# Two-layer conditioned token mixer with pooling, Fourier, attention and gated output

A Trainium2 kernel in Tile, and a series of changes to it. Each change is traced through the code, then its result is given.

The kernel runs two layers over 512 tokens, 256 main and 256 context, with width 2048 in 16 slices of 128; most products use a high and a low float32r part and three matmuls. Startup walks ten groups of slices: `ada_part` matmuls and transposes give a group's modulation, `make_h` writes its `h0` slices, and `work` issues queued projection matmuls between the pieces on a PE stream kept in code order by `tc.manual_schedule`. Chunk 1 (slices below `KS`) and three gates (slices below `KG`) are summed early in `first` and `gfirst`, copied to `part` and `gpart`, and followed by `accs` and `early` in the same PSUM tags. `part` and `gpart` reuse the slots A1 and A0 of the input tiles `x0_1` and `x0_0`. Tracked reads and writes order the engines, and the slot counts of each tag decide which tile may start.

## The inputs

The reference program's inputs, by name, type and shape:

~~~text
x: float32 [1, 256, 2048]
c: float32 [1, 2048]
ctx: float32 [1, 256, 2048]
c_ctx: float32 [2048]
ada_w: float32 [2, 2048, 6144]
ada_b: float32 [2, 6144]
norm_g: float32 [2, 2048]
w_in: float32 [2, 2048, 4608]
q_norm_g: float32 [2, 128]
k_norm_g: float32 [2, 128]
pool_w: float32 [2, 4, 128, 128]
pool_scale: float32 [2, 512]
fourier_w: float32 [2, 4, 128, 128]
w_out: float32 [2, 2048, 2048]
final_norm_g: float32 [2048]
~~~

## The kernel

This version passes the check below. Parts that the changes do not touch are left out, as marked.

~~~python
import math
from contextlib import ExitStack
import numpy as np
import concourse.bacc as bacc
import concourse.bass as bass
import concourse.tile as tile
from concourse import mybir
from concourse._compat import with_exitstack
from concourse.bass_utils import run_bass_kernel_spmd
F32 = mybir.dt.float32
F32R = mybir.dt.float32r
I32 = mybir.dt.int32
BF16 = mybir.dt.bfloat16
AF = mybir.ActivationFunctionType
ALU = mybir.AluOpType
AX = mybir.AxisListType
P = 128
D = 2048
KT = D // P
N = 256
C = 256
T = N + C
NH = 8
EPS = 1e-6
WINDOWS = (2, 4, 8, 16)
AHEAD = 400
ST = 4
KS = 8
ND = (0, 0, 1, 1, 1, 1, 1, 1, 1, 1)
KG = 4
NE = 3
DLOW = -60
LAG_K = 13.0
PFK, QK, Q0 = 2, 1, 1
RATE = 14
LOOK = 42
LATE = 40
WIDE = 3
TJ = 2
T2 = 11
LEAD = 3
LAG_S, LAG_T, LAG_E, LAG_Q = 4.3, 1.4, 5.6, 0.0
GROUPS = (1, 1, 2, 2, 2, 2, 2, 2, 1, 1)
LOW = -400
CHAIN = 200
PRE = 6
FILL = ((1.69, 1.5, 0.55, 1.43, 1.0), (0.04, 1.61, 0.01, 0.66, 0))
VB, VG, VF, VS, VC, VW = 0, 96, 128, 144, 152, 184
# ... lines 49 to 72 left out
):
    nc = tc.nc
    V, S, G, PE = nc.vector, nc.scalar, nc.gpsimd, nc.tensor
    const = ctx.enter_context(tc.tile_pool(name="const", bufs=1))
    hp = ctx.enter_context(tc.tile_pool(name="hp", bufs=1))
    ap_ = ctx.enter_context(tc.tile_pool(name="ap", bufs=1))
    wp = ctx.enter_context(tc.tile_pool(name="wp", bufs=3))
    t2p = ctx.enter_context(tc.tile_pool(name="t2p", bufs=T2))
    sp = ctx.enter_context(tc.tile_pool(name="sp", bufs=4))
    mm = ctx.enter_context(tc.tile_pool(name="mm", bufs=4, space=bass.MemoryType.PSUM))
    sm = ctx.enter_context(tc.tile_pool(name="sm", bufs=4, space=bass.MemoryType.PSUM))
    late = {"f4": ctx.enter_context(tc.tile_pool(name="f4p", bufs=4))}
    count = [0]
    def name(s):
        count[0] += 1
        return f"{s}_{count[0]}"
    def t2(s, shape=(P, 512), dt=F32):
        return t2p.tile(list(shape), dt, tag="t2", name=name(s))
    def mmt():
        return mm.tile([P, 512], F32, tag="mm", name=name("mm"))
    def smt():
        return sm.tile([P, 512], F32, tag="sm", name=name("sm"))
    vt = const.tile([P, VW], F32, name="vt")
    nc.sync.dma_start(vt, vec)
    abq = const.tile([P, 2, 2, KT, 2], F32, name="abq")
    xk = [ap_.tile([P, 4, T], F32, tag=f"A{g}", name=f"x0_{g}") for g in range(4)]
    def load_x(g, n):
        for j in range(0, 4, n):
            nc.sync.dma_start(xk[g][:, j : j + n], xT[:, 4 * g + j : 4 * g + j + n])
    idt = const.tile([P, P], F32, name="idt")
    ones = const.tile([P, P], F32, name="ones")
    V.memset(ones, 1.0)
    epst = const.tile([P, 1], F32, name="epst")
    V.memset(epst, EPS)
    acc = const.tile([P, 64, 2, 2], F32, name="acc")
    V.memset(acc, 0.0)
    ab = [const.tile([P, 2, KT, 2], F32, name=f"ab{l}") for l in range(2)]
    gate = [const.tile([P, KT, 2], F32, name=f"gate{l}") for l in range(2)]
# ... lines 111 to 114 left out
    def silu(dst, src, tmp):
        S.activation(tmp, src, AF.Tanh, scale=0.5)
        V.tensor_scalar(tmp, tmp, 1.0, 0.5, op0=ALU.add, op1=ALU.mult)
        V.tensor_mul(dst, tmp, src)
    def split(src, hi, lo):
        i = S.copy(hi, src)
        V.tensor_sub(lo, src, hi.bitcast(F32))
        return i
    def wpiece(ap, shape):
        with tc.high_priority(offset=ahead[0]):
            raw = wp.tile(list(shape), F32, tag="raw", name=name("raw"))
            nc.sync.dma_start(raw, ap)
            hi = wp.tile(list(shape), F32R, tag="whi", name=name("whi"))
            lo = wp.tile(list(shape), F32R, tag="wlo", name=name("wlo"))
            pace[0] = split(raw, hi, lo)
        return hi, lo
    pace = [None]
    ahead = [0]
    def store_cb(cvk, tp):
        PE.transpose(tp, cvk, idt)
        crow = t2("crow", (32, P))
        S.copy(crow, tp)
        dp = ctx.enter_context(tc.tile_pool(name="dp", bufs=1, space=bass.MemoryType.DRAM))
        cd = dp.tile([32, P], F32, name="cd")
        late["store"] = lambda: nc.sync.dma_start(cd, crow)
        late["cd"] = cd.rearrange("(v k) p -> v (k p)", v=2)
        late["gd"] = dp.tile([KT, P], F32, name="gd")
    def ada_units():
# ... lines 143 to 150 left out
        for seg in segs:
            h = seg[0][1]
            with tc.high_priority(offset=LOW):
                cbt = rp.tile([P, 2, 1024], F32, tag="cbt", bufs=1, name=name("cbt"))
                for v in range(2 if seg[0][0] < 48 else 1):
                    nc.sync.dma_start(cbt[:, v], late["cd"][v, 1024 * h : 1024 * h + 1024].partition_broadcast(P))
            for u, _ in seg:
                with tc.high_priority(offset=LOW):
                    raw = rp.tile([P, 1024], F32, tag="araw", bufs=3, name=name("araw"))
                    d = nc.sync.dma_start(raw, adar[u, h])
                    tc.add_manual_dep(
                        d.ins, pace[0].ins.name, mybir.DependencyInfo(mybir.DependencyClass.Sync, mybir.DependencyReason.DATA)
                    )
                    for v in range(2 if u < 48 else 1):
                        junk = rp.tile([P, 1024], BF16, tag="ajunk", bufs=1, name=name("ajunk"))
# ... lines 166 to 172 left out
    def fill(n=1):
        owed[0] += n
        while owed[0] >= 1 and done[0] < 128:
            owed[0] -= 1
            if next(ada, None) is not None:
                done[0] += 1
    def fill_to(n):
        while done[0] < n:
            fill()
        owed[0] = 0.0
    def ada_cols(dst, u0, b0):
        n = KT
        V.tensor_reduce(dst, acc[:, u0 : u0 + n].rearrange("p u h v -> p u v h"), axis=AX.X, op=ALU.add)
        V.tensor_add(dst, dst, adab[:, b0 : b0 + n].unsqueeze(2).to_broadcast([P, n, 2]))
    def scale_cols(dst, l):
        V.tensor_scalar(dst, dst, 1.0, None, op0=ALU.add)
        V.tensor_mul(dst, dst, ng[:, l * KT : (l + 1) * KT].unsqueeze(2).to_broadcast([P, KT, 2]))
    def rstd_row(ss, r):
        S.activation(r, ss, AF.Sqrt, bias=epst, scale=1.0 / D)
        V.reciprocal(r, r)
        return r
    def rsqrt_small(ss, n, final):
        v = sp.tile([P, n], F32, tag="nv", name=name("nv"))
        V.tensor_scalar(v, ss, 1.0 / P, EPS, op0=ALU.mult, op1=ALU.add)
        y = sp.tile([P, n], F32, tag="ny", name=name("ny"))
        t = sp.tile([P, n], F32, tag="nt", name=name("nt"))
# ... lines 199 to 207 left out
    class H:
        def __init__(self, nt, tag, rot=0):
            self.both = [hp.tile([P, 2, nt], F32R, tag=f"h{(k + rot) % KT}", name=name(tag)) for k in range(KT)]
            self.hi = [t[:, 0] for t in self.both]
            self.lo = [t[:, 1] for t in self.both]
    def make_h(h, k, x, rstd, l, vs=(0, 1)):
        xn = x if vs == (1,) else t2("xn", (P, T))
        al = slice(vs[0] * N, vs[-1] * N + N)
        V.tensor_mul(xn[:, al], x[:, al], rstd[:, al])
        for v in vs:
            c = slice(v * N, v * N + N)
            a1, a0 = ab[l][:, 1, k, v : v + 1], ab[l][:, 0, k, v : v + 1]
            if l == 1:
                S.activation(xn[:, c], xn[:, c], AF.Identity, bias=a0, scale=a1)
            else:
                V.tensor_scalar(xn[:, c], xn[:, c], a1, a0, op0=ALU.mult, op1=ALU.add)
        split(xn[:, al], h.hi[k][:, al], h.lo[k][:, al])
    class Side:
        def __init__(self):
            self.q, self.t = [], 0.0
        def add(self, key, gen, delay, after=None):
            self.q.append([key, gen, self.t + delay, after])
        def step(self, e):
            try:
                cost, lag = next(e[1])
                self.t += cost
                e[2] = self.t + lag
            except StopIteration:
                self.q.remove(e)
        def tick(self, dt):
            self.t += dt
            for e in self.q[:WIDE]:
                if e[2] <= self.t and not any(o[0] == e[3] for o in self.q):
                    self.step(e)
                    return
        def finish(self, key):
            while any(e[0] == key for e in self.q):
                self.step(self.q[0])
    side = Side()
    def b_piece(h, accs, kk, hi, lo, ks=0):
        for tt, a in enumerate(accs):
            c = slice(tt * P, tt * P + P)
            for j in range(2):
                k = 2 * kk + j
                mm3(a, h.hi[k][:, c], h.lo[k][:, c], hi[:, j], lo[:, j], k == ks, k == KT - 1)
                side.tick(0.64)
    def b_chunk(l, ch, h, ntt, nfill, ks=0):
        accs = [mmt() for _ in range(ntt)]
        for kk in range(ks // 2, 8):
            hi, lo = wpiece(wb[l, ch, kk], (P, 2, 512))
            b_piece(h, accs, kk, hi, lo, ks)
            fill(nfill)
        return accs
# ... lines 261 to 277 left out
    def evac_tok(accs, ntt, ncol=512):
        hi, lo = pair8(ntt, (512,))
        with tc.high_priority(offset=AHEAD):
            for tt in range(ntt):
                split(accs[tt], hi[:, tt], lo[:, tt])
        return hi, lo
    def pair8(n, rest):
        q8 = late["q8"]
        if n == 4:
            return [q8.tile([P, n, *rest], F32R, tag="q8", name=name("q8")) for _ in range(2)]
        t = q8.tile([P, 2, n, *rest], F32R, tag="q8", name=name("q8"))
        return t[:, 0], t[:, 1]
    def mm3(o, ah, al, bh, bl, start=True, stop=True):
        PE.matmul(o, ah, bh, start=start, stop=False)
        PE.matmul(o, ah, bl, start=False, stop=False)
        PE.matmul(o, al, bh, start=False, stop=stop)
# ... lines 294 to 297 left out
        def second(g, zs):
            y = smt()
            PE.matmul(y[:, :nt], pwt[:, g], zs, start=True, stop=True)
            for s in range(nst):
                V.scalar_tensor_tensor(
                    mixed[2][:, g, off + s * N : off + s * N + N], y[:, s * N : s * N + N], psc[:, l * 4 + g : l * 4 + g + 1], it[:, g],
                    op0=ALU.mult, op1=ALU.mult,
                )
# ... lines 306 to 322 left out
    def f4(s, shape, dt=F32R):
        return late["f4"].tile(list(shape), dt, tag="f4", name=name(s))
    def fourier_loads(l):
        fwt = t2("fw", (P, 512))
        nc.sync.dma_start(fwt, fw[l])
        cct = t2("cct", (P, 2, P))
        nc.sync.dma_start(cct, cc)
        tabs.update(fw=(fwt, cct))
    def pool_tables(l):
        pwt = t2("pw", (P, 4, P))
        nc.sync.dma_start(pwt, pw[l])
        it = f4("icnt", (P, 4, N), F32)
        nc.sync.dma_start(it, icnt)
        br = []
        for g in range(4):
            bt = t2("band", (P, 2, N))
            nc.sync.dma_start(bt, band[g])
            if g % 2 == 0:
                b2 = f4("bandr", (P, 2, 2, N))
            br.append(b2[:, g % 2])
            S.copy(br[g], bt)
        tabs.update(p=(pwt, it, br))
    def fourier_tables(l):
# ... lines 346 to 348 left out
        dr = wp.tile([P, 2, N], F32, tag="raw", name=name("dft"))
# ... lines 350 to 395 left out
    def rope_tables(l):
# ... lines 397 to 400 left out
        gc = const.tile([P, 2, P], F32, tag="gc", name=name("gc"))
        V.tensor_copy(gc, gt[:, 0:4:2])
        tb_ = []
        for w in range(2):
            tb = const.tile([P, 2, 2, P], F32, tag=f"tab{w}", name=name("tab"))
# ... lines 406 to 410 left out
    def head_rstd(raws, nh, final):
        ss = sp.tile([P, len(raws), nh], F32, tag="ss", name=name("ss"))
        for i, (tt, r) in enumerate(raws):
            sq = t2("sq", (P, nh, P))
            S.activation(sq, r.rearrange("p (h d) -> p h d", d=P), AF.Square)
            V.tensor_reduce(ss[:, i], sq, axis=AX.X, op=ALU.add)
        return rsqrt_small(ss.rearrange("p a b -> p (a b)"), len(raws) * nh, final)
# ... lines 418 to 434 left out
    def evac_raw(accs):
        res = []
        with tc.high_priority(offset=AHEAD):
            for tt, a in enumerate(accs):
                r = t2("raw")
                S.copy(r, a)
                res.append((tt, r))
        return res
    def k_prep(kraw, kT):
# ... lines 444 to 449 left out
        for (tt, r), ko in zip(kraw, kos):
# ... lines 451 to 455 left out
            yield 0.21, 0.8
    def q_prep(qraw, qT, rq):
        rq.append(head_rstd(qraw, 4, P ** -0.5))
        for tt, r in qraw:
            qo = rope_one(tt, r, 4, 0)
            yield 0.0, 3.0 if tt == 0 else 1.0
            tp = smt()
            for hh in range(4):
                PE.transpose(tp[:, hh * P : hh * P + P], qo[:, hh], idt)
            c = slice(tt * P, tt * P + P)
            split(tp.rearrange("p (h n) -> p h n", h=4), qT[0][:, :, c], qT[1][:, :, c])
            yield 0.43, 0.0
    def attention(g, qt, qT, rq, kT, vv, mixed, off):
        rq = rq[0]
        kts = range(4) if qt < 2 else range(2, 4)
        k0, nk = kts[0] * P, len(kts) * P
        c = slice(qt * P, qt * P + P)
        ck = slice(k0, k0 + nk)
        cg = slice(g * P, g * P + P)
        ps = []
        nm = sp.tile([P, 3, 4], F32, tag="nm", name=name("nm"))
        for h in range(4):
            s = smt()
            mm3(s[:, :nk], qT[0][:, h, c], qT[1][:, h, c], kT[0][:, g, ck], kT[1][:, g, ck])
            V.tensor_reduce(nm[:, 0, h : h + 1], s[:, :nk], axis=AX.X, op=ALU.max, negate=True)
            V.tensor_mul(nm[:, 1, h : h + 1], nm[:, 0, h : h + 1], rq[:, 4 * qt + h : 4 * qt + h + 1])
            p = t2("p")
            S.activation(
                p[:, :nk], s[:, :nk], AF.Exp, bias=nm[:, 1, h : h + 1], scale=rq[:, 4 * qt + h : 4 * qt + h + 1],
                accum_out=nm[:, 2, h : h + 1],
            )
            V.reciprocal(nm[:, 2, h : h + 1], nm[:, 2, h : h + 1])
            S.activation(p[:, :nk], p[:, :nk], AF.Copy, scale=nm[:, 2, h : h + 1])
            ps.append(p)
            yield 0.64 * nk / T, LAG_S if h == 3 else LAG_Q
        o = smt()
        prev = None
        def pv(i, kt, ph, pl):
            mm3(o, vv[0][:, kt, cg], vv[1][:, kt, cg], ph, pl, i == 0, i == len(kts) - 1)
        for i, kt in enumerate(kts):
            tp = smt()
            for h in range(4):
                PE.transpose(tp[:, h * P : h * P + P], ps[h][:, i * P : i * P + P], idt)
            ph, pl = t2("pth", (P, 512), F32R), t2("ptl", (P, 512), F32R)
            split(tp, ph, pl)
            if prev:
                yield 0.43, 0.0
                pv(*prev)
                yield 0.64, LAG_T
            else:
                yield 0.43, LAG_T + 0.5
            prev = (i, kt, ph, pl)
        pv(*prev)
        S.copy(mixed[g][:, :, off + qt * P : off + qt * P + P], o.rearrange("p (h n) -> p h n", h=4))
        yield 0.64, 0.0
    def layer(l, h, xs, chunk0):
# ... lines 512 to 517 left out
        else:
            mixed = xs
        accs, early, part, gpart = chunk0()
        for g in (2, 3) if l == 0 else ():
            mixed[g] = ap_.tile([P, 4, T], F32, tag=f"A{g}", name=name("mix"))
        ahead[0] = AHEAD
        u = evac_tok(accs, ntt)
        eg = {m: gate_evac(a, nt) for m, a in early.items()}
        side.add("pool", pool_branch(l, u, mixed, off, nst), LAG_E)
        side.add("ft", fourier_tables(l), 0.0)
        if l == 1:
            side.finish("ss")
            mc = make_ctx()
            next(mc)
        def gated(m, th):
            mx = mixed[m // 4][:, m % 4, off : off + nt]
            V.scalar_tensor_tensor(mx, mx, 0.5, th, op0=ALU.mult, op1=ALU.mult)
        accs = b_chunk(l, 1, h, ntt, FILL[l][0], KS if l == 0 else 0)
        side.finish("pool")
        side.finish("ft")
        for m, th in eg.items():
            gated(m, th)
        if l == 0:
            with tc.high_priority(offset=AHEAD):
                for tt in range(ntt):
                    V.tensor_add(part[:, tt], part[:, tt], accs[tt])
            accs = [part[:, tt] for tt in range(ntt)]
        u = evac_tok(accs, ntt)
        if l == 0:
            mixed[1] = ap_.tile([P, 4, T], F32, tag="A1", name=name("mix"))
        if l == 1:
            list(mc)
        side.add("four", fourier_branch(l, u, mixed, off, nst), LAG_E)
        accs = b_chunk(l, 2, h, 4, FILL[l][1])
        side.finish("four")
        kT = f4("kh", (P, 2, T)), f4("kl", (P, 2, T))
        vv = f4("vh", (P, 4, 2 * P)), f4("vl", (P, 4, 2 * P))
        kraw = []
        with tc.high_priority(offset=AHEAD):
            for tt, a in enumerate(accs):
                r = t2("kraw", (P, 256))
                S.copy(r, a[:, 0:256])
                kraw.append((tt, r))
                split(a[:, 256:512], vv[0][:, tt], vv[1][:, tt])
        side.add("k", k_prep(kraw, kT), 0.0)
        if l == 0:
            for i in range(NE):
                m, gp = 8 + NE + i, gpart[:, i]
                a = a_tile(wg[l, m], h, list(range(KT)), nt, FILL[l][3], KG)
                with tc.high_priority(offset=AHEAD):
                    V.tensor_add(gp, gp, a)
                gated(m, gate_evac(gp, nt))
                eg[m] = None
            mixed[0] = ap_.tile([P, 4, T], F32, tag="A0", name=name("mix"))
        for g in range(2):
            accs = b_chunk(l, 3 + g, h, ntt, FILL[l][2])
            qraw = evac_raw(accs)
            if l == 0:
                side.finish("a0")
                qT = pair8(4, (T,))
            else:
                qT = [a.rearrange("p a (b n) -> p (a b) n", b=2) for a in pair8(2, (2 * N,))]
            rq = []
            side.add(f"q{g}", q_prep(qraw, qT, rq), LAG_E + (1.5 if l == 0 else 0.0), "k")
            for qt in range(ntt):
                side.add(f"a{g}", attention(g, qt, qT, rq, kT, vv, mixed, off), 0.0, f"q{g}")
        korder = list(range(8, 16)) + list(range(8))
        for m in korder:
            if m not in eg:
                th = gate_evac(a_tile(wg[l, m], h, list(range(KT)), nt, FILL[l][3]), nt)
                if m < 8:
                    side.finish(f"a{m // 4}")
                gated(m, th)
        m = H(nt, "m", 8)
        for k in korder:
            split(mixed[k // 4][:, k % 4, off : off + nt], m.hi[k], m.lo[k])
        if l == 0:
            xs = [None] * 4
            for g in (2, 3, 0, 1):
                xs[g] = ap_.tile([P, 4, T], F32, tag=f"A{g}", name=name("x1"))
# ... lines 598 to 603 left out
        rstd = const.tile([P, nt], F32, tag="rstd", name=name("rstd"))
        def finish(k, a, ss_):
            n0, n1 = ss_[0] * N, ss_[-1] * N + N
            for s in ss_:
                x = xs[k // 4][:, k % 4, s * N : s * N + N]
                V.scalar_tensor_tensor(x, a[:, s * N - n0 : s * N - n0 + N], gate[l][:, k, s : s + 1], x, op0=ALU.mult, op1=ALU.add)
            x = xs[k // 4][:, k % 4, n0:n1]
            sq = accv[:, n0:n1] if k == 0 else t2("sq", (P, nt))[:, n0:n1]
            S.activation(sq, x, AF.Square)
            if k == 1:
                dum = sp.tile([P, 1], F32, tag="dum", name=name("dum"))
# ... lines 615 to 617 left out
            elif k:
                def total():
                    ss = smt()[:, : n1 - n0]
                    PE.matmul(ss, ones, accv[:, n0:n1], start=True, stop=False)
                    PE.matmul(ss, ones, sq, start=False, stop=True)
                    rstd_row(ss, rstd[:, n0:n1])
                return total
        for k in range(KT - nst + 1):
# ... lines 626 to 631 left out
        for s in range(2):
            a = mmt()
            c = slice(s * N, s * N + N)
            for half, (hi, lo) in enumerate(ws):
                for j in range(8):
                    kk = korder[half * 8 + j]
                    mm3(a[:, :N], hi[:, j], lo[:, j], m.hi[kk][:, c], m.lo[kk][:, c], half + j == 0, half * 8 + j == 15)
                    if s == 1 and half == 0 and j == TJ:
                        late["between"](xs, rstd, total)
            total = finish(k, a, (s,))
        def later():
            yield 0.0, 3.0
            total()
            yield 0.4, 0.0
        side.add("ss", later(), 0.0)
        return xs, rstd
    def out_tok(xs, m, korder):
        q8, rp = late["q8"], late["rp"]
        res = [q8.tile([P, D], F32, tag="q8", name=name("res")) for _ in range(2)]
        grow = rp.tile([P, D], F32, tag="cbt", bufs=1, name="grow")
        frow = [rp.tile([P, 1024], F32, tag="araw", bufs=3, name=name("frow")) for _ in range(2)]
        for i, f in enumerate(frow):
            nc.sync.dma_start(f, fgr[0, 1024 * i : 1024 * i + 1024].partition_broadcast(P))
        gp = smt()
        gc = sp.tile([P, KT], F32, tag="gcol", bufs=1, name="gcol")
        V.tensor_copy(gc, gate[1][:, :, 0])
        PE.transpose(gp[:KT, :P], gc, idt)
        gr = t2("gr", (KT, P))
        S.copy(gr, gp[:KT, :P])
        nc.sync.dma_start(late["gd"], gr)
        nc.sync.dma_start(grow, late["gd"].rearrange("k p -> (k p)").partition_broadcast(P))
        dum = sp.tile([P, 1], F32, tag="dum", name=name("dum"))
        S.activation(dum, epst, AF.Sqrt)
        def turn():
            for g in range(4):
                for tt in range(2):
                    tp = smt()
                    for j in range(4):
                        PE.transpose(tp[:, j * P : j * P + P], xs[g][:, j, tt * P : tt * P + P], idt)
                    S.copy(res[tt][:, 512 * g : 512 * g + 512], tp)
                    yield 0.43, 1.0
        side.add("turn", turn(), 2.0)
        rt = [sp.tile([P, 2], F32, tag=f"rt{tt}", bufs=1, name=f"rt{tt}") for tt in range(2)]
        ss = [sp.tile([P, 4], F32, tag=f"ssq{tt}", bufs=1, name=f"ssq{tt}") for tt in range(2)]
        def rows(a, tt, kk, hi, lo):
            c = slice(tt * P, tt * P + P)
            for j in range(2):
                k = korder[2 * kk + j]
                mm3(a, m.hi[k][:, c], m.lo[k][:, c], hi[:, j], lo[:, j], 2 * kk + j == 0, 2 * kk + j == KT - 1)
                side.tick(0.64)
        def evac(a, ch, tt):
            c = slice(512 * ch, 512 * ch + 512)
# ... lines 684 to 689 left out
            if ch < 3:
                S.activation(sq, x, AF.Square, accum_out=ss[tt][:, ch : ch + 1])
                V.tensor_mul(x, x, f)
                if ch == 2:
                    r = rt[tt]
                    V.tensor_reduce(r[:, 0:1], ss[tt][:, :3], axis=AX.X, op=ALU.add)
                    V.tensor_scalar(r[:, 0:1], r[:, 0:1], 1.0 / D, EPS, op0=ALU.mult, op1=ALU.add)
                return
            r = rt[tt]
            V.scalar_tensor_tensor(sq, x, 1.0, x, op0=ALU.mult, op1=ALU.mult, accum_out=ss[tt][:, 3:4])
            S.activation(r[:, 1:2], ss[tt][:, 3:4], AF.Sqrt, bias=r[:, 0:1], scale=1.0 / D)
            V.reciprocal(r[:, 1:2], r[:, 1:2])
            for q in (0, 3, 1, 2):
                cq_ = slice(512 * q, 512 * q + 512)
# ... lines 704 to 711 left out
        for ch in range(3):
            accs = [mmt() for _ in range(2)]
            for kk in range(8):
                hi, lo = wpiece(wot[ch, kk], (P, 2, 512))
                for tt in range(2):
                    rows(accs[tt], tt, kk, hi, lo)
            if ch == 0:
                side.finish("turn")
            for tt in range(2):
                evac(accs[tt], ch, tt)
        accs = [mmt() for _ in range(2)]
        ws = []
        for i in range(8 + LEAD):
            if i < 8:
                if i % 5 < 2:
                    with tc.high_priority(offset=ahead[0]):
                        raw = wp.tile([P, 2, 512], F32, tag="raw", name=name("raw"))
                        nc.sync.dma_start(raw, wot[3, i])
                        hi, lo = f4("whi", (P, 2, 512)), f4("wlo", (P, 2, 512))
                        split(raw, hi, lo)
                    ws.append((hi, lo))
                else:
                    ws.append(wpiece(wot[3, i], (P, 2, 512)))
                rows(accs[0], 0, i, *ws[i])
            if i == 7:
# ... lines 737 to 740 left out
    def gate_evac(a, nt):
        with tc.high_priority(offset=AHEAD):
            th = t2("th", (P, nt))
            g = a[:, :nt]
            if nt == N:
                g = t2("gs", (P, N))
                S.copy(g, a[:, N:])
                V.tensor_add(g, g, a[:, :N])
            S.activation(th, g, AF.Tanh, scale=0.5)
            V.scalar_tensor_tensor(th, th, 1.0, g, op0=ALU.add, op1=ALU.mult)
        return th
    for g in range(4):
        load_x(g, 2 if g < 3 else 1)
    cq = [f4("cq", (P, 2, 512), F32) for _ in range(2)]
    h0 = H(T, "h")
    def startup():
        st = tc.tile_pool(name="st", bufs=ST)
        with st as st:
            cs = st.tile([P, KT, 32], F32, tag="cs", bufs=1, name="cs")
            V.memset(cs, 0.0)
            ctmp = st.tile([P, 2 * KT], F32, tag="ctmp", bufs=1, name="ctmp")
            cv = vt[:, VC : VC + 2 * KT]
            S.activation(ctmp, cv, AF.Tanh, scale=0.5)
            dum = sp.tile([P, 1], F32, tag="dum", name="dum0")
            root = S.activation(dum, ctmp[:, 0:1], AF.Sqrt, bias=epst, scale=0.0)
            V.tensor_scalar(ctmp, ctmp, 1.0, 0.5, op0=ALU.add, op1=ALU.mult)
            V.tensor_mul(cs[:, :, 0:2], ctmp.rearrange("p (k v) -> p k v", v=2), cv.rearrange("p (k v) -> p k v", v=2))
            cvk = st.tile([P, 2, KT], F32, tag="cvk", bufs=1, name="cvk")
            V.tensor_copy(cvk, cs[:, :, 0:2].rearrange("p k v -> p v k"))
            rstd = const.tile([P, T], F32, tag="rstd", name="rstd0")
            ss = [smt(), mmt()]
            def stats(g):
                q = [t2("sq") for _ in range(4)]
                for j in range(4):
                    x = xk[g][:, j]
                    if j == 3:
                        V.tensor_mul(q[j], x, x)
                    else:
                        i = S.activation(q[j], x, AF.Square)
                        if g == 0 and j == 0:
                            tc.add_manual_dep(
                                i.ins, root.ins.name, mybir.DependencyInfo(mybir.DependencyClass.NoSync, mybir.DependencyReason.DATA)
                            )
                    if j % 2:
                        V.tensor_add(q[j - 1], q[j - 1], q[j])
                pairs = [(o, c, j) for o, c in zip(ss, halves) for j in (0, 2)]
                for o, c, j in pairs if g == 3 else sorted(pairs, key=lambda e: e[2]):
                    PE.matmul(o[:, :N], ones, q[j][:, c], start=g == 0 and j == 0, stop=g == 3 and j == 2)
            halves = [slice(v * N, v * N + N) for v in range(2)]
            def norm():
                stats(3)
                for o, c in zip(ss, halves):
                    S.activation(rstd[:, c], o[:, :N], AF.Sqrt, bias=epst, scale=1.0 / D)
                for c in halves:
                    V.reciprocal(rstd[:, c], rstd[:, c])
                V.tensor_scalar(adab[:, KT : 2 * KT], adab[:, KT : 2 * KT], 1.0, None, op0=ALU.add)
            first = [mmt() for _ in range(4)]
            early = {}
            gfirst = [smt() for _ in range(NE)]
            accs = []
            part = ap_.tile([P, 4, T], F32, tag="A1", name="part")
            gpart = ap_.tile([P, 4, T], F32, tag="A0", name="gpart")
            backlog, jobs = [], []
            def rows(ready, ch, bs, k, i, b, s0, s1):
                for t, a in enumerate(bs):
                    c = slice(t * P, t * P + P)
                    for n_, (x_, w_) in enumerate(((h0.hi[k], b[0]), (h0.hi[k], b[1]), (h0.lo[k], b[0]))):
                        backlog.append((ready, a, x_[:, c], w_[:, i], s0 and n_ == 0, s1 and n_ == 2))
            def pick(ap, w, k0, n):
                return wpiece(ap[k0 // 2, :, k0 % 2 : k0 % 2 + n], (P, n, w))
            def main(ready, ch, k0, n):
                if ch == 0 and k0 == 0:
                    accs.extend(mmt() for _ in range(4))
                b = pick(wb[0, ch], 512, k0, n)
                for i in range(n):
                    k = k0 + i
                    rows(ready, ch, accs if ch == 0 else first, k, i, b, k == 0, k == (KT if ch == 0 else KS) - 1)
            def gates(ready, w, k0, n):
                if w == 1 and k0 == 0:
                    early.update({8 + i: smt() for i in range(NE)})
                e = pick(wgs[w], NE * P, k0, n)
                for i in range(n):
                    k = k0 + i
                    for t in range(NE):
                        c = slice(t * P, t * P + P)
                        o = early[8 + t] if w else gfirst[t]
                        for n_, (x_, w_) in enumerate(((h0.hi[k], e[0]), (h0.lo[k], e[0]), (h0.hi[k], e[1]))):
                            backlog.append((ready, o, w_[:, i, c], x_, k == 0 and n_ == 0, k == (KT if w else KG) - 1 and n_ == 2))
            def save(dst, src):
                for t, a in enumerate(src):
                    S.copy(dst[:, t], a)
            def work(n):
                while n > 0 and (backlog or jobs):
                    while jobs and len(backlog) < LOOK:
                        f, *a = jobs.pop(0)
                        f(*a)
                    if not backlog or backlog[0][0] > now[0]:
                        return
                    _, o, lt, r, s0, s1 = backlog.pop(0)
                    PE.matmul(o, lt, r, start=s0, stop=s1)
                    if s1 and o is first[-1]:
                        save(part, first)
                    if s1 and o is gfirst[-1]:
                        save(gpart, gfirst)
                    n -= 1
            now = [0]
            def queue(ready, k0, gs):
                for f, kl in ((main, KS), (gates, KG)):
                    jobs.append((f, ready, (k0 < kl) == (f is main), k0, gs))
                for f, kl in ((main, KS), (gates, KG)):
                    if k0 + gs == kl:
                        for k in range(0, kl, 2):
                            jobs.append((f, ready, f is gates, k, 2))
            k0 = 0
            start = [sum(GROUPS[:j]) * P * 4096 for j in range(len(GROUPS))]
            def dvec(j):
                gs, k0, n = GROUPS[j], sum(GROUPS[:j]), P * GROUPS[j] * 1024
                for e in range(ND[j]):
                    if not used[e]:
                        used[e] = True
                        for v in range(2):
                            nc.sync.dma_start(cq[e][:, v], late["cd"][v, 1536 - 512 * e : 2048 - 512 * e].partition_broadcast(P))
                    raw = st.tile([P, 2 * gs, 512], F32, tag="a0", name=name("a0"))
                    pi = start[j] + (3 - e) * n
                    nc.sync.dma_start(raw, ada0[pi : pi + n].rearrange("(p b r) -> p b r", b=2 * gs, r=512))
                    with tc.high_priority(offset=DLOW):
                        for q in range(2 * gs):
                            for v in range(2):
                                V.scalar_tensor_tensor(
                                    t2("junk") if v == 0 else raw[:, q], raw[:, q], 1.0, cq[e][:, v], op0=ALU.mult, op1=ALU.mult,
                                    accum_out=abq[:, e, q // gs, k0 + q % gs, v : v + 1],
                                )
            used = [False, False]
            def piece(j, kk):
                n, w_ = P * GROUPS[j] * 1024, 256 * GROUPS[j]
                raw = st.tile([P, 4, w_], F32, tag="a0", name=name("a0"))
                pi = start[j] + kk * n
                nc.sync.dma_start(raw, ada0[pi : pi + n].rearrange("(p k n) -> p k n", k=4, n=w_))
                return raw
            def ada_part(a, raw, kk, first_, last, w_):
                for i in range(4):
                    PE.matmul(
                        a[32 * i : 32 * i + 32, :w_], cs[:, 4 * kk + i], raw[:, i], start=first_, stop=last, tile_position=(0, 32 * i)
                    )
            def warm(n):
                for _ in range(n):
                    PE.matmul(gfirst[0][:, :P], ones, ones, start=True, stop=True)
            with tc.manual_schedule(engines={mybir.EngineType.PE}):
                warm(10)
                for g in range(3):
                    stats(g)
                norm()
                for j, gs in enumerate(GROUPS):
                    a = smt()
                    w_ = 256 * gs
                    npc = 4 - ND[j]
                    raws = []
                    for kk in range(npc):
                        raws.append(piece(j, kk))
                        if j == 1 and kk == 3:
                            late["store"]()
                        if kk == 0 and ND[j] and j < 5:
                            dvec(j)
                        if kk == npc - 1 and 5 <= j + 1 < len(GROUPS):
                            dvec(j + 1)
                        now[0] = 4 * j + kk + 4 - npc
                        if kk + 4 - npc == (PFK if j else 3):
                            queue(4 * j + 4 + (QK if j else Q0), k0, gs)
                        if j == 0 and kk == 3:
                            nc.sync.dma_start(idt, ident)
                        ada_part(a, raws[kk], kk, kk == 0, kk == npc - 1, w_)
                        if j == 0 and kk < 3:
                            warm(2)
                        if j == 1 and kk < 2:
                            warm(3 - 2 * kk)
                        work(RATE * gs // 2)
                    with tc.high_priority(offset=CHAIN if j == 0 else 0):
                        ev = t2("ev")
                        S.copy(ev[:, :w_], a[:, :w_])
                        if j:
                            work(4)
                        else:
                            warm(3)
                        for q in range(2 * gs):
                            PE.transpose(a[:, q * P : q * P + P], ev[:, q * P : q * P + P], idt)
                        if j:
                            work(4)
                        else:
                            store_cb(cvk, a[:32, 2 * P : 3 * P])
                            warm(2)
                        red = sp.tile([P, 2, gs, 2], F32, tag="red", name=name("red"))
                        V.tensor_reduce(
                            red.rearrange("p w k v -> p (w k) v"), a[:, :w_].rearrange("p (q g r) -> p q r g", g=4, r=32)[:, :, 0:2, :],
                            axis=AX.X, op=ALU.add,
                        )
                        dst = ab[0][:, :, k0 : k0 + gs]
                        bias = adab[:, : 2 * KT].rearrange("p (w k) -> p w k", w=2)[:, :, k0 : k0 + gs]
                        for e in range(ND[j]):
                            V.tensor_add(red, red, abq[:, e, :, k0 : k0 + gs])
                        V.tensor_add(dst, red, bias.unsqueeze(3).to_broadcast([P, 2, gs, 2]))
                        V.tensor_mul(dst[:, 1], dst[:, 1], ng[:, k0 : k0 + gs].unsqueeze(2).to_broadcast([P, gs, 2]))
                        for i in range(gs):
                            k = k0 + i
                            for vs in ((0,), (1,)) if k == 0 else ((0, 1),):
                                make_h(h0, k, xk[k // 4][:, k % 4], rstd, 0, vs)
                    k0 += gs
                now[0] = 10 ** 6
                work(LATE)
                pool_tables(0)
                fourier_loads(0)
                work(10 ** 6)
                rope_tables(0)
        late["q8"] = ctx.enter_context(tc.tile_pool(name="q8p", bufs=2))
        late["rp"] = ctx.enter_context(tc.tile_pool(name="rp", bufs=2))
        fill(PRE)
        return accs, early, part, gpart
    def between(xs, rstd, total):
        fill_to(96)
        ada_cols(ab[1][:, 0], 16, 48)
        ada_cols(ab[1][:, 1], 32, 64)
        scale_cols(ab[1][:, 1], 1)
        late["h1"] = h1 = H(T, "h")
        total()
        for k in range(KT):
            make_h(h1, k, xs[k // 4][:, k % 4], rstd, 1, (0,))
    late["between"] = between
    xs, rstd = layer(0, h0, None, startup)
    h1 = late["h1"]
    x1, rstd1 = xs, rstd
    def make_ctx():
        for k in (8, 9, 10, 11, 12, 13, 14, 15, 0, 1, 2, 3, 4, 5, 6, 7):
            make_h(h1, k, x1[k // 4][:, k % 4], rstd1, 1, (1,))
            if k in (11, 15):
                yield
    late["make_ctx"] = make_ctx
    layer(1, h1, xs, lambda: (b_chunk(1, 0, h1, 2, 0), {}, None, None))
def _order():
    h = N // 2
    return np.concatenate([np.arange(h + 1), N - np.arange(1, h)])
def _tables():
# ... lines 981 to 983 left out
    icnt = np.zeros((P, 4, N), np.float32)
    for gi, win in enumerate(WINDOWS):
        lo = np.clip(t - win // 2, 0, N - 1)
        hi = np.clip(t + (win - win // 2) - 1, 0, N - 1)
# ... lines 988 to 1008 left out
def _layout(x, c, ctx, c_ctx, ada_w, ada_b, norm_g, w_in, q_norm_g, k_norm_g, pool_w, pool_scale, fourier_w, w_out, final_norm_g):
# ... lines 1010 to 1012 left out
    def cols(a):
        return a.reshape(-1, P).T
# ... lines 1015 to 1019 left out
    )
    ps, k0 = [], 0
    for gs, nd in zip(GROUPS, ND):
        c = slice(k0 * P, (k0 + gs) * P)
        a0 = np.concatenate([ada_w[0, :, :D][:, c], ada_w[0, :, D : 2 * D][:, c]], 1)
        for q in range(4):
# ... lines 1026 to 1039 left out
    def sw(g):
        return g.reshape(2, 2, 2, 32)[:, :, ::-1].reshape(2, P)
# ... lines 1042 to 1047 left out
_NAMES = ["xT", "vec", "ada0", "adar", "wb", "wg", "wo", "wot", "fgr", "wgs", "gqk", "pw", "fw", "rope", "band", "icnt", "dft0", "cc", "ident"]
def _result(y):
    return np.ascontiguousarray(y.reshape(N, D)[np.argsort(_order())]).reshape(1, N, D)
def kernel(**inputs):
# ... lines 1052 to 1054 left out
    for n in _NAMES:
        a = arrays[n]
        feeds[f"in_{n}"] = a
        args[n] = nc.dram_tensor(f"in_{n}", a.shape, mybir.dt.from_np(a.dtype), kind="ExternalInput").ap()
    args["out"] = nc.dram_tensor("out_0", (2, P, D), F32, kind="ExternalOutput").ap()
# ... lines 1060 to 1064 left out
~~~

## The check

Each version is built for the chip and then run in the instruction-level simulator with its race detector on. The run must end, and the outputs must be finite and agree with the reference within bounds. A version can fail by a data race (a PSUM bank conflict among them), a semaphore race, a deadlock, NaN or inf, wrong values, a read of memory that it has not written, or a refusal by the build. The simulator fills memory that was never written with NaN and refuses most reads of bytes that still belong to an earlier tile. Tile gives a tile its slot at its first write; tiles of one tag take their slots in the order in which the code first writes them, while other ready work may be reordered; a deadlock over slots is found when the kernel is built.

## Change 1, to the kernel above

~~~diff
--- before.py
+++ after.py
@@ -25,8 +25,8 @@
 WINDOWS = (2, 4, 8, 16)
 AHEAD = 400
 ST = 4
-KS = 8
-ND = (0, 0, 1, 1, 1, 1, 1, 1, 1, 1)
+KS = 2
+ND = (0, 0, 0, 0, 0, 1, 1, 1, 1, 1)
 KG = 4
 NE = 3
 DLOW = -60
@@ -752,6 +752,7 @@
     for g in range(4):
         load_x(g, 2 if g < 3 else 1)
     cq = [f4("cq", (P, 2, 512), F32) for _ in range(2)]
+    lent = [hp.tile([P, 2, T], F32, tag=f"h{k}", name=f"lent{k}") for k in (14, 15)]
     h0 = H(T, "h")
     def startup():
         st = tc.tile_pool(name="st", bufs=ST)
@@ -800,6 +801,7 @@
             accs = []
             part = ap_.tile([P, 4, T], F32, tag="A1", name="part")
             gpart = ap_.tile([P, 4, T], F32, tag="A0", name="gpart")
+            spare = [lent[t // 2][:, t % 2] for t in range(4)]
             backlog, jobs = [], []
             def rows(ready, ch, bs, k, i, b, s0, s1):
                 for t, a in enumerate(bs):
@@ -856,7 +858,7 @@
             def dvec(j):
                 gs, k0, n = GROUPS[j], sum(GROUPS[:j]), P * GROUPS[j] * 1024
                 for e in range(ND[j]):
-                    if not used[e]:
+                    if ND[j - 1] < ND[j] and not used[e]:
                         used[e] = True
                         for v in range(2):
                             nc.sync.dma_start(cq[e][:, v], late["cd"][v, 1536 - 512 * e : 2048 - 512 * e].partition_broadcast(P))
@@ -896,13 +898,11 @@
                     npc = 4 - ND[j]
                     raws = []
                     for kk in range(npc):
-                        raws.append(piece(j, kk))
                         if j == 1 and kk == 3:
                             late["store"]()
-                        if kk == 0 and ND[j] and j < 5:
-                            dvec(j)
-                        if kk == npc - 1 and 5 <= j + 1 < len(GROUPS):
+                        if kk == npc - 1 and j + 1 < len(GROUPS):
                             dvec(j + 1)
+                        raws.append(piece(j, kk))
                         now[0] = 4 * j + kk + 4 - npc
                         if kk + 4 - npc == (PFK if j else 3):
                             queue(4 * j + 4 + (QK if j else Q0), k0, gs)
@@ -944,6 +944,8 @@
                             for vs in ((0,), (1,)) if k == 0 else ((0, 1),):
                                 make_h(h0, k, xk[k // 4][:, k % 4], rstd, 0, vs)
                     k0 += gs
+                    if k0 == 8:
+                        save(part, spare)
                 now[0] = 10 ** 6
                 work(LATE)
                 pool_tables(0)
~~~

The change sets KS to 2, starts the ND vector share at the sixth group, issues dvec one group ahead, declares lent tiles on tags h14 and h15, and copies spare into part at k0 == 8. Two things are to be checked: whether part can take A1 from x0_1 without waiting on PE work behind the accs matmuls, and whether spare is written before save(part, spare) reads it.

`ap_` has `bufs=1`, so `x0_1` holds the only A1 slot until its last readers, the `make_h` calls for k = 4 to 7 in groups j = 3 and 4, are done. With `KS = 2` the stop into `first[-1]` belongs to k = 1, whose rows are ready at 9: j = 2, kk = 1. That `work` issues 12 matmuls into `first`, emits `save(part, first)` and issues 2 gate matmuls. At kk = 2 come 7 more gate matmuls, then 7 into `accs`.

Tag mm has 4 slots, all held by `first`. The first `accs` matmul waits for the copies into `part`, the copies wait for A1, and A1 waits for `make_h` at k = 7. Its read of `x0_1` goes with a t2 tile that is first written after `ev` of j = 4, so it needs the `ada_part` matmuls of j = 4, which stand behind the `accs` matmul on PE. The circle is closed.

The diff introduces `spare` and uses it only as the source of `save(part, spare)`, so that copy would read unwritten memory. This second fault is not reached, because the slot circle already stops the build.

Verdict: it deadlocks.

Result: the version deadlocked.

~~~text
DeadlockException: Deadlock detected!
Tile part_153 (needed by I-413, InstTensorCopy from kernel.py::833) is waiting for a slot of tag 'A1' of pool 'ap' (bufs=1); all of that tag's slots are held by x0_1_86.
Tile mm_69_343 (needed by I-438, InstMatmult from kernel.py::842) is waiting for a slot of tag 'mm' of pool 'mm' (bufs=4); all of that tag's slots are held by mm_21_146, mm_22_147, mm_23_148, mm_24_149.
Tile whi_102_515 (needed by I-517, InstTensorCopy from kernel.py::120) is waiting for a slot of tag 'whi' of pool 'wp' (bufs=3); all of that tag's slots are held by whi_74_349, whi_85_427, whi_89_453.
Tile a0_108_558 (needed by I-559, InstDMACopy from kernel.py::880) is waiting for a slot of tag 'a0' of pool 'st' (bufs=4); all of that tag's slots are held by a0_104_532, a0_87_445, a0_96_497, a0_97_503.
[cut]
~~~

## Change 2, to the kernel above

~~~diff
--- before.py
+++ after.py
@@ -25,8 +25,8 @@
 WINDOWS = (2, 4, 8, 16)
 AHEAD = 400
 ST = 4
-KS = 8
-ND = (0, 0, 1, 1, 1, 1, 1, 1, 1, 1)
+KS = 2
+ND = (0, 0, 0, 0, 0, 1, 1, 1, 1, 1)
 KG = 4
 NE = 3
 DLOW = -60
@@ -752,6 +752,7 @@
     for g in range(4):
         load_x(g, 2 if g < 3 else 1)
     cq = [f4("cq", (P, 2, 512), F32) for _ in range(2)]
+    lent = [hp.tile([P, 2, T], F32, tag=f"h{k}", name=f"lent{k}") for k in (14, 15)]
     h0 = H(T, "h")
     def startup():
         st = tc.tile_pool(name="st", bufs=ST)
@@ -800,6 +801,7 @@
             accs = []
             part = ap_.tile([P, 4, T], F32, tag="A1", name="part")
             gpart = ap_.tile([P, 4, T], F32, tag="A0", name="gpart")
+            spare = [lent[t // 2][:, t % 2] for t in range(4)]
             backlog, jobs = [], []
             def rows(ready, ch, bs, k, i, b, s0, s1):
                 for t, a in enumerate(bs):
@@ -839,7 +841,8 @@
                     _, o, lt, r, s0, s1 = backlog.pop(0)
                     PE.matmul(o, lt, r, start=s0, stop=s1)
                     if s1 and o is first[-1]:
-                        save(part, first)
+                        for t, a in enumerate(first):
+                            S.copy(spare[t], a)
                     if s1 and o is gfirst[-1]:
                         save(gpart, gfirst)
                     n -= 1
@@ -856,7 +859,7 @@
             def dvec(j):
                 gs, k0, n = GROUPS[j], sum(GROUPS[:j]), P * GROUPS[j] * 1024
                 for e in range(ND[j]):
-                    if not used[e]:
+                    if ND[j - 1] < ND[j] and not used[e]:
                         used[e] = True
                         for v in range(2):
                             nc.sync.dma_start(cq[e][:, v], late["cd"][v, 1536 - 512 * e : 2048 - 512 * e].partition_broadcast(P))
@@ -896,13 +899,11 @@
                     npc = 4 - ND[j]
                     raws = []
                     for kk in range(npc):
-                        raws.append(piece(j, kk))
                         if j == 1 and kk == 3:
                             late["store"]()
-                        if kk == 0 and ND[j] and j < 5:
-                            dvec(j)
-                        if kk == npc - 1 and 5 <= j + 1 < len(GROUPS):
+                        if kk == npc - 1 and j + 1 < len(GROUPS):
                             dvec(j + 1)
+                        raws.append(piece(j, kk))
                         now[0] = 4 * j + kk + 4 - npc
                         if kk + 4 - npc == (PFK if j else 3):
                             queue(4 * j + 4 + (QK if j else Q0), k0, gs)
~~~

The change sets KS to 2, moves the ND vector share to later groups, issues dvec one group ahead, and copies first into spare, on lent tiles tagged h14 and h15. Two things are to be checked: whether the lent tiles give up their slots before h0 writes k = 14 and 15, and whether part holds the partial sums when layer adds accs to it.

`S.copy(spare[t], a)` is emitted at the stop into `first[-1]`, which with `KS = 2` belongs to k = 1 and is issued at j = 2, kk = 1. It is the only access the diff gives to `lent`. The copies need only the finished `first` matmuls, so the slots h14 and h15 fall free after them. `h0` first writes k = 14 in group j = 8 and k = 15 in j = 9. The lent tiles give up their slots in time, and `first` is released for `accs`.

`part` was filled by `save(part, first)` in `work`, and the diff replaces that line. The remaining `save` fills `gpart`. `startup` still returns `part`, and `layer` runs `V.tensor_add(part[:, tt], part[:, tt], accs[tt])`. This instruction is the first to write `part`, so it takes A1 there, and it reads the same bytes as an input. Those bytes were last written as `x0_1`.

The simulator refuses the read. A chip would add input activations in place of the k = 0 and 1 partial sums, so it would be wrong too.

Verdict: it reads memory that it has not written, or goes out of bounds.

Result: the version read memory that it had not written, or went out of bounds.

~~~text
RuntimeError: Attempt to read data for sbuf tensor part_153 (id: 44) accessed memory that's potentially conflicting with
  - x0_1_86 (line 98, id: 9)
~~~

## Change 3, to the kernel above

~~~diff
--- before.py
+++ after.py
@@ -25,9 +25,9 @@
 WINDOWS = (2, 4, 8, 16)
 AHEAD = 400
 ST = 4
-KS = 8
-ND = (0, 0, 1, 1, 1, 1, 1, 1, 1, 1)
-KG = 4
+KS = 4
+ND = (0, 0, 0, 0, 0, 1, 1, 1, 1, 1)
+KG = 2
 NE = 3
 DLOW = -60
 LAG_K = 13.0
@@ -752,6 +752,7 @@
     for g in range(4):
         load_x(g, 2 if g < 3 else 1)
     cq = [f4("cq", (P, 2, 512), F32) for _ in range(2)]
+    lent = [hp.tile([P, 2, T], F32, tag=f"h{k}", name=f"lent{k}") for k in (14, 15)]
     h0 = H(T, "h")
     def startup():
         st = tc.tile_pool(name="st", bufs=ST)
@@ -800,6 +801,7 @@
             accs = []
             part = ap_.tile([P, 4, T], F32, tag="A1", name="part")
             gpart = ap_.tile([P, 4, T], F32, tag="A0", name="gpart")
+            spare = [lent[t // 2][:, t % 2] for t in range(4)]
             backlog, jobs = [], []
             def rows(ready, ch, bs, k, i, b, s0, s1):
                 for t, a in enumerate(bs):
@@ -839,7 +841,8 @@
                     _, o, lt, r, s0, s1 = backlog.pop(0)
                     PE.matmul(o, lt, r, start=s0, stop=s1)
                     if s1 and o is first[-1]:
-                        save(part, first)
+                        for t, a in enumerate(first):
+                            S.copy(spare[t], a)
                     if s1 and o is gfirst[-1]:
                         save(gpart, gfirst)
                     n -= 1
@@ -856,7 +859,7 @@
             def dvec(j):
                 gs, k0, n = GROUPS[j], sum(GROUPS[:j]), P * GROUPS[j] * 1024
                 for e in range(ND[j]):
-                    if not used[e]:
+                    if ND[j - 1] < ND[j] and not used[e]:
                         used[e] = True
                         for v in range(2):
                             nc.sync.dma_start(cq[e][:, v], late["cd"][v, 1536 - 512 * e : 2048 - 512 * e].partition_broadcast(P))
@@ -896,13 +899,11 @@
                     npc = 4 - ND[j]
                     raws = []
                     for kk in range(npc):
-                        raws.append(piece(j, kk))
                         if j == 1 and kk == 3:
                             late["store"]()
-                        if kk == 0 and ND[j] and j < 5:
-                            dvec(j)
-                        if kk == npc - 1 and 5 <= j + 1 < len(GROUPS):
+                        if kk == npc - 1 and j + 1 < len(GROUPS):
                             dvec(j + 1)
+                        raws.append(piece(j, kk))
                         now[0] = 4 * j + kk + 4 - npc
                         if kk + 4 - npc == (PFK if j else 3):
                             queue(4 * j + 4 + (QK if j else Q0), k0, gs)
@@ -944,6 +945,8 @@
                             for vs in ((0,), (1,)) if k == 0 else ((0, 1),):
                                 make_h(h0, k, xk[k // 4][:, k % 4], rstd, 0, vs)
                     k0 += gs
+                    if k0 == 8:
+                        save(part, spare)
                 now[0] = 10 ** 6
                 work(LATE)
                 pool_tables(0)
~~~

The change sets KS to 4 and KG to 2, moves the ND vector share later, and routes first through spare on lent tiles into part at k0 == 8. Two things are to be checked: whether spare is written before save(part, spare) and released before h0 needs h14 and h15, and whether gpart can take A0 from x0_0 without waiting on PE work behind the early matmuls.

With `KS = 4` the stop into `first[-1]` belongs to k = 3. Its rows are ready at 13: 14 of the 24 matmuls go out at j = 3, kk = 1 and the other 10 at kk = 2, where the copies into `spare` are emitted. `save(part, spare)` stands after j = 4, when k0 is 8, and `h0` first writes tags h14 and h15 in j = 8 and 9. That place holds.

With `KG = 2` the stop into `gfirst[-1]` belongs to k = 1, ready at 9. At j = 2, kk = 1, `work` issues 12 matmuls into `first` and 2 gate matmuls; at kk = 2 it issues 7 gate matmuls, emits `save(gpart, gfirst)`, then issues 7 into `early`.

Tag sm has 4 slots: three held by `gfirst`, one by `a` of j = 2. The `gfirst` slots wait for `gpart`, which waits for A0, held by `x0_0` until `make_h` at k = 3. The read of `x0_0` in that call goes with a t2 tile that is first written after `ev` of j = 2, so it needs `ada_part` at kk = 3; the release of `a` needs that and the transposes of j = 2. All of these stand behind the `early` matmul on PE. Nothing can move.

Verdict: it deadlocks.

Result: the version deadlocked.

~~~text
DeadlockException: Deadlock detected!
Tile gpart_154 (needed by I-433, InstTensorCopy from kernel.py::833) is waiting for a slot of tag 'A0' of pool 'ap' (bufs=1); all of that tag's slots are held by x0_0_85.
Tile sm_69_343 (needed by I-436, InstMatmult from kernel.py::842) is waiting for a slot of tag 'sm' of pool 'sm' (bufs=4); all of that tag's slots are held by sm_25_150, sm_26_151, sm_27_152, sm_79_387.
Tile whi_102_508 (needed by I-510, InstTensorCopy from kernel.py::120) is waiting for a slot of tag 'whi' of pool 'wp' (bufs=3); all of that tag's slots are held by whi_73_348, whi_84_422, whi_87_439.
Tile a0_108_555 (needed by I-556, InstDMACopy from kernel.py::881) is waiting for a slot of tag 'a0' of pool 'st' (bufs=4); all of that tag's slots are held by a0_104_525, a0_89_449, a0_95_489, a0_96_495.
[cut]
~~~

## Change 4, to the kernel above

~~~diff
--- before.py
+++ after.py
@@ -884,7 +884,7 @@
                     )
             def warm(n):
                 for _ in range(n):
-                    PE.matmul(gfirst[0][:, :P], ones, ones, start=True, stop=True)
+                    PE.matmul(first[3][:, :P], ones, ones, start=True, stop=True)
             with tc.manual_schedule(engines={mybir.EngineType.PE}):
                 warm(10)
                 for g in range(3):
~~~

The change makes warm write its throwaway matmuls into first[3] instead of gfirst[0]. Two things are to be checked: whether every warm matmul precedes the first accumulating matmul into first[3] in PE order, and whether ss[1] and the other first tiles still get their slots of tag mm when first[3] takes one at the start.

`warm` is called with 10 before `stats`, with 2 at each of kk = 0 to 2 of j = 0, then 3 and 2 around the first transposes, then 3 and 1 at kk = 0 and 1 of j = 1. Rows of k = 0 are ready at 5, which is j = 1, kk = 1, and `work` stands after `warm` there. Its 7 matmuls go 3, 3 and 1 into `first[0]`, `first[1]` and `first[2]`; `first[3]` begins at kk = 2. The Trainium skill's page "TensorE: Matmul & The Clock Gate" says matmuls start and complete in program order. The opening matmul of `first[3]` has `start=True` and covers all 512 columns, so it overwrites the 128 that `warm` wrote.

Tag mm has 4 slots. First writes come as `first[3]`, `ss[1]`, `first[0]`, `first[1]`, `first[2]`, so only the fifth waits. `ss[1]` is last read by the Sqrt activation in `norm`, and its matmuls end with `stats(3)`, before the group loop. It is released without any PE work behind `first[2]`.

Verdict: it passes the check.

Result: the version passed the check.

## Change 5, to the kernel above

~~~diff
--- before.py
+++ after.py
@@ -25,9 +25,9 @@
 WINDOWS = (2, 4, 8, 16)
 AHEAD = 400
 ST = 4
-KS = 8
-ND = (0, 0, 1, 1, 1, 1, 1, 1, 1, 1)
-KG = 4
+KS = 4
+ND = (0, 0, 0, 0, 0, 1, 1, 1, 1, 1)
+KG = 2
 NE = 3
 DLOW = -60
 LAG_K = 13.0
@@ -856,7 +856,7 @@
             def dvec(j):
                 gs, k0, n = GROUPS[j], sum(GROUPS[:j]), P * GROUPS[j] * 1024
                 for e in range(ND[j]):
-                    if not used[e]:
+                    if ND[j - 1] < ND[j] and not used[e]:
                         used[e] = True
                         for v in range(2):
                             nc.sync.dma_start(cq[e][:, v], late["cd"][v, 1536 - 512 * e : 2048 - 512 * e].partition_broadcast(P))
@@ -896,13 +896,11 @@
                     npc = 4 - ND[j]
                     raws = []
                     for kk in range(npc):
-                        raws.append(piece(j, kk))
                         if j == 1 and kk == 3:
                             late["store"]()
-                        if kk == 0 and ND[j] and j < 5:
-                            dvec(j)
-                        if kk == npc - 1 and 5 <= j + 1 < len(GROUPS):
+                        if kk == npc - 1 and j + 1 < len(GROUPS):
                             dvec(j + 1)
+                        raws.append(piece(j, kk))
                         now[0] = 4 * j + kk + 4 - npc
                         if kk + 4 - npc == (PFK if j else 3):
                             queue(4 * j + 4 + (QK if j else Q0), k0, gs)
~~~

The change sets KS to 4 and KG to 2, starts the ND vector share at the sixth group, and issues dvec one group ahead, before the piece load. Two things are to be checked: whether gpart can take A0 from x0_0 without waiting on PE work behind the early matmuls, and whether part can take A1 from x0_1 without waiting on PE work behind the accs matmuls.

With `KG = 2` the stop into `gfirst[-1]` belongs to k = 1, ready at 9. At j = 2, kk = 1, `work` issues 12 matmuls into `first` and 2 gate matmuls. At kk = 2 it issues 7 gate matmuls, emits `save(gpart, gfirst)` and issues 7 into `early`. Tag sm has 4 slots, three under `gfirst` and one under `a` of j = 2. The first `early` matmul waits for one of them. `gfirst` waits for the copies into `gpart`, these for A0, and A0 for `make_h` at k = 3. The read of `x0_0` in that call goes with a t2 tile that is first written after `ev` of j = 2, so it needs `ada_part` at kk = 3; the release of `a` needs that and the transposes of j = 2, all behind the `early` matmul on PE. The circle is closed.

`part` holds a second one. `save(part, first)` is emitted at j = 3, kk = 2. After 18 gate matmuls, the `work(4)` ahead of that group's transposes reaches `accs`, whose four mm slots sit under `first`. A1 waits for k = 7 in j = 4, behind them. PE stops in j = 2, so the `gpart` circle is met first.

Verdict: it deadlocks.

Result: the version deadlocked.

~~~text
DeadlockException: Deadlock detected!
Tile gpart_152 (needed by I-431, InstTensorCopy from kernel.py::831) is waiting for a slot of tag 'A0' of pool 'ap' (bufs=1); all of that tag's slots are held by x0_0_85.
Tile sm_69_341 (needed by I-434, InstMatmult from kernel.py::840) is waiting for a slot of tag 'sm' of pool 'sm' (bufs=4); all of that tag's slots are held by sm_25_148, sm_26_149, sm_27_150, sm_79_385.
Tile whi_102_506 (needed by I-508, InstTensorCopy from kernel.py::120) is waiting for a slot of tag 'whi' of pool 'wp' (bufs=3); all of that tag's slots are held by whi_73_346, whi_84_420, whi_87_437.
Tile a0_108_553 (needed by I-554, InstDMACopy from kernel.py::878) is waiting for a slot of tag 'a0' of pool 'st' (bufs=4); all of that tag's slots are held by a0_104_523, a0_89_447, a0_95_487, a0_96_493.
[cut]
~~~

## Change 6, on top of change 4

~~~diff
--- before.py
+++ after.py
@@ -26,7 +26,7 @@
 AHEAD = 400
 ST = 4
 KS = 8
-ND = (0, 0, 1, 1, 1, 1, 1, 1, 1, 1)
+ND = (0, 0, 0, 0, 0, 1, 1, 1, 1, 1)
 KG = 4
 NE = 3
 DLOW = -60
@@ -578,7 +578,7 @@
             else:
                 qT = [a.rearrange("p a (b n) -> p (a b) n", b=2) for a in pair8(2, (2 * N,))]
             rq = []
-            side.add(f"q{g}", q_prep(qraw, qT, rq), LAG_E + (1.5 if l == 0 else 0.0), "k")
+            side.add(f"q{g}", q_prep(qraw, qT, rq), LAG_E, "k")
             for qt in range(ntt):
                 side.add(f"a{g}", attention(g, qt, qT, rq, kT, vv, mixed, off), 0.0, f"q{g}")
         korder = list(range(8, 16)) + list(range(8))
@@ -749,8 +749,8 @@
             S.activation(th, g, AF.Tanh, scale=0.5)
             V.scalar_tensor_tensor(th, th, 1.0, g, op0=ALU.add, op1=ALU.mult)
         return th
-    for g in range(4):
-        load_x(g, 2 if g < 3 else 1)
+    for g in range(3):
+        load_x(g, 2)
     cq = [f4("cq", (P, 2, 512), F32) for _ in range(2)]
     h0 = H(T, "h")
     def startup():
@@ -856,7 +856,7 @@
             def dvec(j):
                 gs, k0, n = GROUPS[j], sum(GROUPS[:j]), P * GROUPS[j] * 1024
                 for e in range(ND[j]):
-                    if not used[e]:
+                    if ND[j - 1] < ND[j] and not used[e]:
                         used[e] = True
                         for v in range(2):
                             nc.sync.dma_start(cq[e][:, v], late["cd"][v, 1536 - 512 * e : 2048 - 512 * e].partition_broadcast(P))
@@ -886,31 +886,29 @@
                 for _ in range(n):
                     PE.matmul(first[3][:, :P], ones, ones, start=True, stop=True)
             with tc.manual_schedule(engines={mybir.EngineType.PE}):
-                warm(10)
                 for g in range(3):
                     stats(g)
-                norm()
                 for j, gs in enumerate(GROUPS):
                     a = smt()
                     w_ = 256 * gs
                     npc = 4 - ND[j]
                     raws = []
                     for kk in range(npc):
-                        raws.append(piece(j, kk))
+                        if j == 0 and kk == 1:
+                            load_x(3, 1)
                         if j == 1 and kk == 3:
                             late["store"]()
-                        if kk == 0 and ND[j] and j < 5:
-                            dvec(j)
-                        if kk == npc - 1 and 5 <= j + 1 < len(GROUPS):
+                        if kk == npc - 1 and j + 1 < len(GROUPS):
                             dvec(j + 1)
+                        raws.append(piece(j, kk))
                         now[0] = 4 * j + kk + 4 - npc
                         if kk + 4 - npc == (PFK if j else 3):
                             queue(4 * j + 4 + (QK if j else Q0), k0, gs)
+                        if j == 0 and kk == 2:
+                            norm()
                         if j == 0 and kk == 3:
                             nc.sync.dma_start(idt, ident)
                         ada_part(a, raws[kk], kk, kk == 0, kk == npc - 1, w_)
-                        if j == 0 and kk < 3:
-                            warm(2)
                         if j == 1 and kk < 2:
                             warm(3 - 2 * kk)
                         work(RATE * gs // 2)
~~~

The change moves load_x(3) and norm into the first group's loop, drops some warm calls, starts the ND vector share at the sixth group, issues dvec one group ahead, and shortens the q_prep delay. Two things are to be checked: whether stats(3) follows the x0_3 load and rstd is complete before make_h reads it, and whether cq[0] is loaded from cd before dvec's products read it.

`load_x(3, 1)` stands at j = 0, kk = 1 and issues four DMAs into `xk[3]`. `norm()` stands at kk = 2 and calls `stats(3)`, which reads those bytes, so each read waits for its load. The `ss` accumulation opens in `stats(0)` and stops in `stats(3)`; the `ada_part` matmuls between go to `a`, another tile and bank. `stats(3)` waits on DMA, ScalarE, VectorE and earlier PE work, so no later PE instruction is needed. `norm` then writes Sqrt and reciprocals over both halves. The first `make_h` comes after kk = 3 and reads `rstd` through a tracked dependency, so it finds it complete.

`ND` is 0 for j below 5, so the first `dvec` with a loop trip is `dvec(5)`, called at j = 4, kk = 3. There `ND[4] < ND[5]` and `used[0]` is False, so two DMAs load `cq[0]` from `cd`. `late["store"]()` wrote `cd` at j = 1, kk = 3, and the load waits for it. The products read `cq[0]` after that load and free the a0 slot of `raw` without group 4's matmuls or transposes; `dvec(6)` to `dvec(9)` find it loaded and unchanged.

Verdict: it passes the check.

Result: the version passed the check.

## Change 7, to the kernel above

~~~diff
--- before.py
+++ after.py
@@ -26,7 +26,7 @@
 AHEAD = 400
 ST = 4
 KS = 8
-ND = (0, 0, 1, 1, 1, 1, 1, 1, 1, 1)
+ND = (0, 0, 0, 0, 0, 1, 1, 1, 1, 1)
 KG = 4
 NE = 3
 DLOW = -60
@@ -831,8 +831,8 @@
                     S.copy(dst[:, t], a)
             def work(n):
                 while n > 0 and (backlog or jobs):
-                    while jobs and len(backlog) < LOOK:
-                        f, *a = jobs.pop(0)
+                    while jobs and len(backlog) < LOOK and not any(b[1] is o for b in backlog for o in jobs[0][0]):
+                        _, f, *a = jobs.pop(0)
                         f(*a)
                     if not backlog or backlog[0][0] > now[0]:
                         return
@@ -846,17 +846,17 @@
             now = [0]
             def queue(ready, k0, gs):
                 for f, kl in ((main, KS), (gates, KG)):
-                    jobs.append((f, ready, (k0 < kl) == (f is main), k0, gs))
+                    jobs.append(((), f, ready, (k0 < kl) == (f is main), k0, gs))
                 for f, kl in ((main, KS), (gates, KG)):
                     if k0 + gs == kl:
                         for k in range(0, kl, 2):
-                            jobs.append((f, ready, f is gates, k, 2))
+                            jobs.append((first if f is main else gfirst, f, ready, f is gates, k, 2))
             k0 = 0
             start = [sum(GROUPS[:j]) * P * 4096 for j in range(len(GROUPS))]
             def dvec(j):
                 gs, k0, n = GROUPS[j], sum(GROUPS[:j]), P * GROUPS[j] * 1024
                 for e in range(ND[j]):
-                    if not used[e]:
+                    if ND[j - 1] < ND[j] and not used[e]:
                         used[e] = True
                         for v in range(2):
                             nc.sync.dma_start(cq[e][:, v], late["cd"][v, 1536 - 512 * e : 2048 - 512 * e].partition_broadcast(P))
@@ -896,13 +896,11 @@
                     npc = 4 - ND[j]
                     raws = []
                     for kk in range(npc):
-                        raws.append(piece(j, kk))
                         if j == 1 and kk == 3:
                             late["store"]()
-                        if kk == 0 and ND[j] and j < 5:
-                            dvec(j)
-                        if kk == npc - 1 and 5 <= j + 1 < len(GROUPS):
+                        if kk == npc - 1 and j + 1 < len(GROUPS):
                             dvec(j + 1)
+                        raws.append(piece(j, kk))
                         now[0] = 4 * j + kk + 4 - npc
                         if kk + 4 - npc == (PFK if j else 3):
                             queue(4 * j + 4 + (QK if j else Q0), k0, gs)
~~~

The change starts the ND vector share at the sixth group, issues dvec one group ahead, and holds catch-up jobs in work while backlog still has matmuls into first or gfirst. Two things are to be checked: whether every held job is later released and its rows issued once, and whether the a0 tile dvec takes ahead of piece is released without needing that piece's group.

Each job now starts with a list: `()` for a group's own rows, `first` or `gfirst` for a catch-up. `work` holds the head job only while `backlog` has `LOOK` entries or more or some `b[1] is o`, so a held job implies a backlog that is not empty. The same loop pops that backlog from the front as `now[0]` reaches each ready value. When the last entry into the listed tiles is popped, or the backlog is empty, `any` is False and the job runs once `backlog` is below `LOOK`. `jobs.pop(0)` removes it, so its rows go out once and in the old order. After the groups, `now[0] = 10 ** 6` and `work(10 ** 6)` drain what is left.

`dvec(5)`, at j = 4, kk = 3, is the first call with a loop trip. Tag a0 has 4 slots; its `raw` comes fourth after three pieces, and `piece(4, 3)` takes a slot freed by `ada_part` at kk = 0. The 8 products that release `raw` read `raw` and `cq[0]`, loaded from `cd` stored in j = 1. They write `abq`, which group 5 adds. Nothing of group 4's matmuls or transposes is needed.

Verdict: it passes the check.

Result: the version passed the check.
